# A change to a kernel

A Trainium2 kernel in raw Bass. Each change is traced through the code before it is run; then its result is given, and at the end why.

## The inputs

From the reference program:

~~~python
D_MODEL = 2048
BATCH = 1
SEQ = 256
DEPTH = 1
EPS = 1e-6
N_BRANCH = 3
BRANCH_WIDTH = D_MODEL // 4
SGU_GROUPS = 8
SGU_GROUP_DIM = BRANCH_WIDTH // SGU_GROUPS
SGU_CHUNK = 128
MOBA_HEADS = 8
MOBA_HEAD_DIM = BRANCH_WIDTH // MOBA_HEADS
MOBA_BLOCK = 256
MOBA_TOPK = 3
MOBA_QBLOCK = 64
POOL_WINDOWS = (2, 4, 8, 16)
POOL_GROUPS = 4
POOL_GROUP_DIM = BRANCH_WIDTH // POOL_GROUPS
IN_SPLIT_POINTS = tuple(BRANCH_WIDTH * i for i in range(1, 7))
IN_WIDTH = 6 * BRANCH_WIDTH + N_BRANCH * D_MODEL
D_FF = 11 * D_MODEL // 4
CONV_WIDTH = 3
N_MOD = 6
_first_inputs = first_inputs
_narrow_inputs = first_inputs
N_META = 16
MLA_HEADS = 16
Q_LORA = 512
KV_LORA = 512
QK_NOPE = 128
QK_ROPE = 64
V_HEAD = 128
ROPE_THETA = 10000.0
Q_BLOCK = 128
SSM_WIDTH = 1024
SSM_GROUP = 16
SSM_GROUPS = SSM_WIDTH // SSM_GROUP
SSM_STATE = 64
DT_MIN = 1e-3
DT_MAX = 1e-1
N_BRANCH_2 = 2
D_FF_2 = -(-8 * D_MODEL // (3 * 256)) * 256
OFF_Q = Q_LORA
OFF_KV = OFF_Q + KV_LORA
def setup_inputs(seed=0):
    out = dict(first_inputs(seed))
    for name, value in second_inputs(seed + 1).items():
        if name != "x":
            out[name + "_2"] = value
    return out
def setup_inputs(seed=0):
    import zlib
    import numpy as np
    out = dict(_drawn_inputs(seed))
    spreads = {}
    factors = {'meta_tokens_2': 8.0,
     'norm_mix_2': 8.0,
     'w_in_2': 4.114,
     'norm_q_2': 8.0,
     'w_q_up_2': 8.0,
     'norm_kv_2': 8.0,
     'w_kv_up_2': 7.282,
     'w_attn_proj_2': 7.275,
     'ssm_lambda_re_2': 64.0,
     'ssm_lambda_im_2': 64.0,
     'ssm_log_step_2': 64.0,
     'ssm_b_re_2': 64.0,
     'ssm_b_im_2': 64.0,
     'ssm_c_re_2': 64.0,
     'ssm_c_im_2': 64.0,
     'ssm_d_2': 5.05,
     'w_glu_val_2': 4.436,
     'w_glu_gate_2': 8.0,
     'w_out_2': 3.797,
     'norm_ffn_2': 64.0,
     'norm_final_2': 7.662}
    for name, (base, spread) in spreads.items():
        noise = np.random.default_rng([zlib.crc32(name.encode()), seed]).standard_normal(out[name].shape)
        drawn = base * np.exp(spread * noise) if base else spread * noise
        out[name] = __import__('jax').numpy.asarray(drawn.astype(out[name].dtype))
    for name, factor in factors.items():
        out[name] = (out[name] * factor).astype(out[name].dtype)
    return out
~~~

## The kernel

This version passes the check below. Parts that the changes do not touch are left out, as marked.

~~~python
from contextlib import ExitStack, contextmanager
import numpy as np
import concourse.bass as bass
from concourse import mybir
F32 = mybir.dt.float32
F32R = mybir.dt.float32r
ALU = mybir.AluOpType
ACT = mybir.ActivationFunctionType
AX = mybir.AxisListType
P = 128
D = 2048
KD = D // P
S = 256
TT = S // P
META = 16
L = S + META
C = 512
GK = 4
# ... lines 19 to 25 left out
HEADS2, NOPE, ROPE = 16, 128, 64
SCALE1 = DH1 ** -0.5
SCALE2 = (NOPE + ROPE) ** -0.5
LAT = 512
SSM = 1024
KS = SSM // P
# ... lines 32 to 72 left out
    def add(self, n=1):
        self.k += n
@contextmanager
def engine_loop(eng, times, *tallies):
    with eng.Fori(0, times) as i:
        for t, per in tallies:
            t.base, t.k, t.i, t.per = t.base + t.k, 0, i, per
        yield i
        for t, per in tallies:
            assert t.k == per, [(a.k, b) for a, b in tallies]
    for t, per in tallies:
        t.base, t.k, t.i = t.base + per * times, 0, None
class Chain:
    def __init__(self, eng, sem):
        self.eng, self.sem, self.t = eng, sem, Tally()
# ... lines 88 to 91 left out
def block_program(nc, a, out):
    with ExitStack() as ctx:
# ... lines 94 to 100 left out
        def sem(name):
            if name not in sems:
                sems[name] = ctx.enter_context(nc.semaphore(name))
            return sems[name]
        raw = at("w_raw", [P, 4, GK, C], 0)
        whi = at("w_hi", [P, 2, GK, C], 32, F32R)
        wlo = at("w_lo", [P, 2, GK, C], 48, F32R)
# ... lines 108 to 116 left out
        rope = small("rope_tab", [P, 2, 3, 32])
# ... lines 118 to 126 left out
        rsum = small("row_sum", [P, 4])
        rinv = small("row_inv", [P, 4])
        ssmd = small("ssm_d", [P, KS])
        tril = small("tril", [P, P])
        U = 87.8125
        assert pos[0] <= U, pos
        def u(name, shape, kb, dt=F32):
            return at(name, shape, U + kb, dt)
# ... lines 135 to 178 left out
        qlT = [u("qlT_hi", [P, 4, S], 98, F32R), u("qlT_lo", [P, 4, S], 102, F32R)]
# ... lines 180 to 184 left out
        X0 = 64 - U
# ... lines 186 to 205 left out
        knat = u("local_nat", [P, P], 96.25)
        tmp1, tmp2 = u("pool_tmp1", [P, 320], 96.75), u("pool_tmp2", [P, 320], 30.375)
        eyek = u("eye_local", [P, P], 117.75)
# ... lines 209 to 223 stand in the diff
        mxT = [u("mxT_hi", [P, KD, S], 66, F32R), u("mxT_lo", [P, KD, S], 82, F32R)]
        m2 = u("m2", [P, TT, D], 98)
        rowM = u("rowM", [P, D], 48)
        junk2 = u("junk2", [P, D], 64)
        junk3 = u("junk3", [P, D], 32)
        fin = u("fin", [P, TT, D], 0)
        rowF = u("rowF", [P, D], 16)
        acc = [ctx.enter_context(nc.psum_tensor(f"acc{i}", [P, 2, C], F32)) for i in range(2)]
# ... lines 232 to 239 left out
        tp_full, tp_hi = sem("tp_full"), sem("tp_hi")
# ... lines 241 to 251 left out
        def _(sp):
            def load(slot, src):
                sp.dma_start(raw[:, slot].rearrange("p k c -> p (k c)"), src).then_inc(raw_in[slot], 16)
# ... lines 255 to 258 left out
            with sp.Fori(1, N_FRONT // 4) as i:
                for j in range(4):
                    sp.wait_ge(ada_used, (i - 1) * 4 + j + 1)
                    load(j, row(a["ada_stream"], i * 4 + j))
            for j in range(4):
                sp.wait_ge(ada_used, N_FRONT - 3 + j)
                load(j, a["w_stream"][j])
            def load_ada(dst, slot, src):
                sp.dma_start(dst[slot][:].rearrange("p k c -> p (k c)"), src).then_inc(ada_in[slot], 16)
            for j in range(2):
                load_ada(ada1, j, a["ada_stream"][N_FRONT + j])
            with sp.Fori(0, 3) as i:
                for s in range(16):
                    sp.wait_ge(lo_made, i * 16 + s + 1)
                    load(s % 4, row(a["w_stream"], i * 16 + s + 4))
                    if s % 4 < 3:
                        r = s // 4 * 3 + s % 4
                        sp.wait_ge(mod_used, i * 12 + r + 1)
                        load_ada(ada1, r % 2, row(a["ada_stream"], i * 12 + r + N_FRONT + 2))
            for s in range(16):
                sp.wait_ge(lo_made, 48 + s + 1)
                load(s % 4, a["w_stream"][48 + s + 4])
                r = 36 + s // 4 * 3 + s % 4
                if s % 4 < 3 and r + 2 < A_IN:
                    sp.wait_ge(mod_used, r + 1)
                    load_ada(ada1, r % 2, a["ada_stream"][N_FRONT + r + 2])
            with sp.Fori(0, 5) as i:
                for j in range(4):
                    sp.wait_ge(lo_made, i * 4 + j + 65)
                    load(j, row(a["w_stream"], i * 4 + j + 68))
            sp.wait_ge(pe_used, G_IN1 + G_MERGE)
            for j in range(2):
                load_ada(ada2, j, a["ada_stream"][N_FRONT + A_IN + j])
            for s in range(G_OUT1):
                g_ = G_IN1 + G_MERGE + s
                sp.wait_ge(lo_made, g_ + 1)
                load(s % 4, a["w_stream"][g_ + 4])
                if s + 2 < A_OUT:
                    sp.wait_ge(mod_used, A_IN + s + 1)
                    load_ada(ada2, s % 2, a["ada_stream"][N_FRONT + A_IN + s + 2])
            def stream(g0, g1):
                with sp.Fori(0, (g1 - g0) // 4) as i:
                    for j in range(4):
                        sp.wait_ge(lo_made, i * 4 + (g0 + j + 1))
                        load(j, row(a["w_stream"], i * 4 + (g0 + j + 4)))
            def one(g_):
                sp.wait_ge(lo_made, g_ + 1)
# ... lines 306 to 308 left out
            for s in range(8):
                one(g_lat + 8 + s)
                if s % 4 == 3:
                    n = s // 4
                    sp.wait_ge(sem("u_nat"), n + 1)
                    sp.dma_start(a["u_dram"][:, 4 * n:4 * n + 4], uT[:, 4 * n:4 * n + 4]).then_inc(sem("u_out"), 16)
            sp.wait_ge(sem("u_out"), 32)
            sp.wait_ge(sem("latT"), 1)
# ... lines 317 to 320 left out
            for n in range(8):
                for s in range(4):
                    one(g_lat + 16 + 4 * n + s)
                sp.wait_ge(sem("g_act"), n + 1)
                sp.dma_start(a["g_dram"][n], gst[n % 2][:]).then_inc(sem("g_saved"), 16)
            def local(j):
                sp.wait_ge(sem("k_nat"), j + 1)
                sp.dma_start(a["k_dram"][j], knat[:]).then_inc(sem("k_out"), 16)
                sp.wait_ge(sem("k_out"), 16 * (j + 1))
                if j >= 2:
                    sp.wait_ge(sem("y_full"), j - 1)
                for k in range(CH4):
                    s0 = CH4 - 1 - k
                    w = (CH4 - s0) * 32
                    sp.dma_start(ml[j % 2][k * 32:(k + 1) * 32, :, s0 * 32:P],
                                 a["k_dram"][j].rearrange("(q c) w -> c q w", q=4)[:, :, 0:w]).then_inc(sem("ml_in"), 16)
            gh = G_BEFORE_HEADS
            one(gh)
            one(gh + 1)
            local(0)
            for j in range(KS):
                one(gh + 2 + 2 * j)
                one(gh + 3 + 2 * j)
# ... lines 344 to 350 stand in the diff
                                 ys[t * 32:(t + 1) * 32].rearrange("p (j q) c -> p j q c", q=4)[:, :, q]).then_inc(sem("y_out"), 16)
            sp.wait_ge(sem("y_out"), 256)
            sp.dma_start(ysn[:], a["y_dram"]).then_inc(sem("y_in"), 16)
            one(gh + 18)
            one(gh + 19)
            stream(gh + 20, N_GROUPS - 4)
            for t in range(TT):
                sp.wait_ge(sem("fin"), t + 1)
                sp.dma_start(out[0, t * P:(t + 1) * P], fin[:, t]).then_inc(sem("out"), 16)
            sp.wait_ge(sem("out"), 16 * TT)
        @block.gpsimd
        def _(pool):
# ... lines 363 to 365 left out
            def fetch(name, dst, src):
                pool.dma_start(dst, src).then_inc(sem("ld_" + name), 16)
# ... lines 368 to 456 left out
            rsqrt_mean(LAT, [(P, 0, 2)])
            rsqrt_mean(LAT, [(P, 3, 5), (META, 5, 6)])
            fetch("mask2", mask2[:], a["mask2"])
            pool.wait_ge(sem("latT"), 1)
            fetch("ssm_w", braw[:, 0], a["ssm_b_re"])
            fetch("ssm_w", braw[:, 1], a["ssm_b_im"])
# ... lines 463 to 468 stand in the diff
            pool.wait_ge(sem("u_out"), 32)
            g.memset(bsrc[:], 0.0)
            g.memset(ml[0][:], 0.0)
# ... lines 472 to 547 left out
            def table(j):
# ... lines 549 to 565 left out
                if j >= 2:
                    pool.wait_ge(sem("y_full"), j - 1)
# ... lines 568 to 572 left out
                halves(c5[b], 1, 5, ALU.subtract)
# ... lines 574 to 577 left out
                pv = [Pt[:, r, tiles].unsqueeze(3).to_broadcast([P, 4, NA4, NB4]) for r in range(2)]
                qv = [Qt[:, r, tiles].unsqueeze(2).to_broadcast([P, 4, NA4, NB4]) for r in range(2)]
                cmul((w[:, 0], w[:, 1]), pv, qv, tmp1[:, 0:4 * NCH].rearrange("p (q a e) -> p q a e", q=4, e=NB4))
                chain(g.tensor_copy(mgt[b][:, :, 1:NCH], mag4[:, tiles].unsqueeze(2).to_broadcast([P, 4, NCH - 1])))
                pool.sem_inc(sem("w_made"), 1)
            for j in range(KS):
# ... lines 584 to 590 stand in the diff
                if n >= 2:
                    pool.wait_ge(sem("g_used"), n - 1)
                fetch(f"gate{n % 2}", gbuf[n % 2][:], a["g_dram"][n])
            pool.wait_ge(sem("mixT"), 1)
            fetch("rowM", rowM[:], bc(a["norm_ffn"]))
            rsqrt_mean(D, [(P, 0, 2)])
# ... lines 597 to 600 left out
        def _(act):
            chain = Chain(act, sem("act_chain"))
            m, rounds, his = Tally(), Tally(), Tally()
            sc = nc.scalar
            def split():
# ... lines 606 to 610 left out
                sc.activation(whi[:, s % 2], raw[:, s % 4], ACT.Copy).then_inc(hi_made, 1)
                m.add()
            def turn_hi(dst, w=2 * S):
                act.wait_ge(tp_full, rounds.n + 1)
                sc.activation(dst, tp[rounds.slot % 2][:, 0:w], ACT.Copy).then_inc(tp_hi, 1)
                rounds.add()
            def turns_hi(dst, n):
                for k in range(n // 2):
                    turn_hi(dst[:, 2 * k:2 * k + 2, :].rearrange("p a b -> p (a b)"))
# ... lines 620 to 626 left out
            sc.activation(cond[:], cond[:], ACT.Silu).then_inc(sem("cond"), 1)
# ... lines 628 to 633 left out
            def in1(cn, func):
# ... lines 635 to 638 left out
                if func:
                    v = pg[:, bass.ds(cn, 1)].rearrange("p a t c -> p (a t c)")
                    sc.activation(v, v, func).then_inc(sem("p_act"), 1)
# ... lines 642 to 655 left out
            for k in range(4):
                act.wait_ge(sem("pool_y"), k + 1)
                chain(sc.activation(yp[:, k], ms[k % 2][:, S:2 * S], ACT.Copy, scale=pscale[:, k:k + 1]))
                sc.activation(y3T[0][:, 2, k], yp[:, k], ACT.Copy).then_inc(sem("yp_hi"), 1)
            units = Tally()
            def exps(sct, w):
                act.wait_ge(sem("max"), units.n + 1)
                s, f = units.slot % 2, units.slot % 4
                sc.activation(sct[:, s, 0:w], sct[:, s, 0:w], ACT.Exp, bias=nmax[:, f:f + 1],
                              accum_out=rsum[:, f:f + 1]).then_inc(sem("exp"), 1)
# ... lines 666 to 700 left out
            def up1(c, last=False):
# ... lines 702 to 712 left out
                sc.activation(zc[:, 0:2], zc[:, 0:2], ACT.Gelu_apprx_tanh).then_inc(sem("z_gelu"), 1)
# ... lines 714 to 716 left out
                sc.activation(hid[0][:, bass.ds(c * 2, 2), :], zc[:, 0:2], ACT.Copy).then_inc(sem("hid_hi"), 1)
# ... lines 718 to 742 left out
            sc.activation(krwh[:], krw[:], ACT.Copy).then_inc(sem("krw_hi"), 1)
# ... lines 744 to 753 left out
            squares(lambda k: kvlat[:META, 2], lambda k: latsq[:META, :], META, (5,)).then_inc(sem("ssq"), 1)
# ... lines 755 to 762 left out
            sc.activation(scol[:, 7], scol[:, 7], ACT.Sin).then_inc(sem("trig"), 1)
            sc.activation(scol[:, 8], scol[:, 8], ACT.Sin).then_inc(sem("trig"), 1)
# ... lines 765 to 775 left out
            def turn_copy(parts):
                act.wait_ge(tp_full, rounds.n + 1)
                t = tp[rounds.slot % 2]
                for dst, np_, c0, c1 in parts:
                    ins = sc.activation(dst, t[:np_, c0:c1], ACT.Copy)
                ins.then_inc(tp_free[rounds.slot % 2], 1)
                rounds.add()
            def q_copy(j):
                act.wait_ge(sem("qn_full"), j + 1)
                sc.activation(qnT[j % 2][:].rearrange("p h s -> p (h s)"), acc[0][:, 0], ACT.Copy).then_inc(sem("qn"), 1)
            def k_copy(j):
                act.wait_ge(sem("kn_full"), j + 1)
                sc.activation(knT[j % 2][:], acc[1][:, :, 0:L], ACT.Copy).then_inc(sem("kn"), 1)
# ... lines 789 to 796 stand in the diff
            def p_copy(n):
                w = (n % 2 + 1) * P
                turn_copy([(pT2[:, n % 2, 0:w], P, 0, w), (pT2[:META, n % 2, 2 * P:3 * P], META, 2 * P, 3 * P)])
            def unit_exp(n):
                exps(sc2, META + (n % 2 + 1) * P)
            act.wait_ge(sem("g_saved"), 16 * 8)
            q_copy(0)
            k_copy(0)
            split()
# ... lines 806 to 816 stand in the diff
                p_copy(0)
                if more:
                    split()
                unit_exp(2)
# ... lines 821 to 846 stand in the diff
                split()
            glu = Tally()
            with engine_loop(act, 2, (m, 8), (glu, 2)) as i:
                for j in range(2):
                    for _ in range(2):
                        split()
                    act.wait_ge(pe_used, m.n - 2)
                    sc.activation(gtmp[:, j], bank(0)[:], ACT.Sigmoid).then_inc(sem("glu_sig"), 1)
                    for _ in range(2):
                        split()
                    glu.add()
            turns_hi(mxT[0], KD)
# ... lines 859 to 865 left out
            def up2(c):
# ... lines 867 to 873 left out
                sc.activation(hid[0][:, bass.ds(c * 2, 2), :], zc[:, 0:2], ACT.Copy).then_inc(sem("hid_hi"), 1)
# ... lines 875 to 885 left out
        def _(dve):
            chain = Chain(dve, sem("dve_chain"))
            m, chunks, rounds, los, norms = Tally(), Tally(), Tally(), Tally(), Tally()
            v = nc.vector
            def split():
                s = m.slot
                dve.wait_ge(hi_made, m.n + 1)
                v.tensor_tensor(wlo[:, s % 2], raw[:, s % 4], whi[:, s % 2].bitcast(F32), ALU.subtract).then_inc(lo_made, 1)
# ... lines 894 to 901 left out
            def turn_lo(lo, hi, w=2 * S):
                dve.wait_ge(tp_hi, los.n + 1)
                v.tensor_tensor(lo, tp[rounds.slot % 2][:, 0:w], hi.bitcast(F32), ALU.subtract).then_inc(tp_free[rounds.slot % 2], 1)
                los.add()
                rounds.add()
            def turns_lo(dst, n):
                for k in range(n // 2):
                    lo, hi = (d[:, 2 * k:2 * k + 2, :].rearrange("p a b -> p (a b)") for d in (dst[1], dst[0]))
                    turn_lo(lo, hi)
            def turn_copy(parts):
                dve.wait_ge(tp_full, rounds.n + 1)
                t = tp[rounds.slot % 2]
                for dst, np_, c0, c1 in parts:
                    ins = v.tensor_copy(dst, t[:np_, c0:c1])
                ins.then_inc(tp_free[rounds.slot % 2], 1)
                rounds.add()
            def turned():
                for b in range(2):
                    dve.wait_ge(tp_free[b], rounds.on_bank(b))
# ... lines 921 to 958 left out
            def in1(cn, turn, jj, with_ada):
# ... lines 960 to 965 left out
                dve.wait_ge(sem(f"ld_brow{jj % 2}"), (turn + 1) * 16)
# ... lines 967 to 974 left out
            def mod_bias(c0, c1, total):
                dve.wait_ge(mod_sum, total)
                v.tensor_tensor(mcol[:, c0:c1], mcol[:, c0:c1], ms[0][:, 0:c1 - c0], ALU.add).then_inc(sem("mod_cols"), 1)
# ... lines 978 to 1008 left out
            for k in range(4):
                dve.wait_ge(sem("yp_hi"), k + 1)
                v.tensor_tensor(y3T[1][:, 2, k], yp[:, k], y3T[0][:, 2, k].bitcast(F32), ALU.subtract).then_inc(sem("yp_lo"), 1)
# ... lines 1012 to 1025 left out
            outs = Tally()
            def unit_out(parts, dst, src):
                f = outs.slot % 4
                if parts:
                    turn_copy(parts)
                else:
                    dve.wait_ge(sem("exp"), outs.n + 1)
                chain(v.reciprocal(rinv[:, f:f + 1], rsum[:, f:f + 1]))
                dve.wait_ge(sem("pv"), outs.n + 1)
                v.tensor_scalar(dst, src, rinv[:, f:f + 1], None, ALU.mult).then_inc(sem("o_free"), 1)
                outs.add()
            slopes = [2.0 ** (-(8.0 / HEADS1) * (h + 1)) for h in range(HEADS1)]
            for hp in range(4):
                turn_copy([(qkT[:, hp % 2].rearrange("p a b -> p (a b)"), P, 0, C)])
                def unit(n):
                    h, qt = divmod(n, 2)
# ... lines 1042 to 1044 left out
                for n in range(4):
                    h, qt = divmod(n, 2)
# ... lines 1047 to 1083 left out
            dve.wait_ge(acc_free, chunks.n)
# ... lines 1085 to 1100 left out
            def up1(c, last=False):
# ... lines 1102 to 1122 left out
                v.tensor_tensor(lo, zc[:, 0:2], hi.bitcast(F32), ALU.subtract).then_inc(sem("hid_lo"), 1)
# ... lines 1124 to 1141 left out
            dve.wait_ge(acc_free, chunks.n)
# ... lines 1143 to 1151 left out
            v.tensor_tensor(krwl[:], krw[:], krwh[:].bitcast(F32), ALU.subtract).then_inc(sem("krw_lo"), 1)
# ... lines 1153 to 1156 left out
            def rotate(dst, src, cos, sin, tmp):
                x1, x2 = half_of(src, 0), half_of(src, 1)
                chain(v.tensor_tensor(tmp[0], x1, cos, ALU.mult))
                chain(v.tensor_tensor(tmp[1], x2, sin, ALU.mult))
                chain(v.tensor_tensor(tmp[2], x2, cos, ALU.mult))
                chain(v.tensor_tensor(tmp[3], x1, sin, ALU.mult))
                chain(v.tensor_tensor(half_of(dst, 0), tmp[0], tmp[1], ALU.subtract))
                chain(v.tensor_tensor(half_of(dst, 1), tmp[2], tmp[3], ALU.add))
# ... lines 1165 to 1168 left out
            v.tensor_copy(krT[0:ROPE, :], ms[1][0:ROPE, 0:L]).then_inc(sem("kr_copied"), 1)
            dve.wait_ge(tp_full, rounds.n + 1)
# ... lines 1171 to 1212 left out
            def exp(dst, z):
# ... lines 1214 to 1268 left out
            def scans(j):
                mg = mgt[j % 2][:].rearrange("p q c -> p (q c)")
                for r in range(2):
                    ins = v.tensor_tensor_scan(zz[:, r].rearrange("p q c -> p (q c)"), mg,
                                               vv[:, r].rearrange("p q c -> p (q c)"), 0.0, ALU.mult, ALU.add)
                chain(ins)
            def rotate_out(j):
                if j:
                    dve.wait_ge(sem("y_full"), j)
                cs_ = slice(MCH - 1, NCH - 1)
# ... lines 1279 to 1284 left out
                chain(tt(t1, zr, wi, ALU.mult))
                tt(xx[:, 0], xx[:, 0], t0, ALU.subtract)
                chain(tt(xx[:, 1], xx[:, 1], t1, ALU.add))
# ... lines 1288 to 1304 stand in the diff
                dve.sem_inc(tp_free[rounds.slot % 2], 1)
                dve.sem_inc(sem("k_nat"), 1)
                rounds.add(1)
# ... lines 1308 to 1354 stand in the diff
                    dve.wait_ge(sem("ys_hi"), 1)
                    v.tensor_tensor(ysT[1][:].rearrange("p j (c t) -> p j c t", t=CH4), ysn[:].rearrange("p j t c -> p j c t"),
                                    ysT[0][:].rearrange("p j (c t) -> p j c t", t=CH4).bitcast(F32),
                                    ALU.subtract).then_inc(sem("ys_lo"), 1)
# ... lines 1359 to 1386 left out
            dve.wait_ge(acc_free, chunks.n)
# ... lines 1388 to 1395 left out
            with engine_loop(dve, FC // 2, (m, 8), (chunks, 2), (up2, 2), (chain.t, 2)) as i:
                for j in range(2):
# ... lines 1398 to 1404 left out
                    v.tensor_tensor(lo, zc[:, 0:2], hi.bitcast(F32), ALU.subtract).then_inc(sem("hid_lo"), 1)
# ... lines 1406 to 1414 left out
            dve.wait_ge(acc_free, chunks.n)
# ... lines 1416 to 1420 left out
        def _(pe):
            m, chunks, rounds = Tally(), Tally(), Tally()
            mm, tr = nc.tensor.matmul, nc.tensor.transpose
            def begin_chunk():
                if not chunks.early(2):
                    pe.wait_ge(acc_free, chunks.n - 1)
                b = bank(chunks.slot)
                chunks.add()
                return b
            def begin_group():
                pe.wait_ge(lo_made, m.n + 1)
                return m.slot % 2
            def end_group(ins):
                ins.then_inc(pe_used, 1)
                m.add()
            def three(o, sh, sl, mh, ml, start, stop, share=False):
                mm(o, sl, mh, start=start, stop=False, skip_group_check=share)
                mm(o, sh, ml, start=False, stop=False, skip_group_check=share)
                return mm(o, sh, mh, start=False, stop=stop, skip_group_check=share)
            def rows_chunk(xT, tiles, groups, off=0, k0=0, meta=None, hidden=None):
                b = begin_chunk()
                k = 0
                kt = sum(groups)
                for n in groups:
                    s = begin_group()
                    if hidden and k + n == kt:
                        pe.wait_ge(sem("hid_lo"), hidden)
                    for t in range(tiles):
                        for q in range(n):
                            c0 = off + t * P
                            ins = three(b[:, t], xT[0][:, k0 + k + q, c0:c0 + P], xT[1][:, k0 + k + q, c0:c0 + P],
                                        whi[:, s, q], wlo[:, s, q], k + q == 0, k + q == kt - 1)
                    if meta is not None:
                        for q in range(n):
                            ins = three(meta[0:META, :], xT[0][:, k + q, 0:META], xT[1][:, k + q, 0:META],
# ... lines 1456 to 1461 stand in the diff
                    s = begin_group()
                    for f in range(4):
                        for q in range(GK):
                            k = g * GK + q
                            ins = three(b[:, f], whi[:, s, q, f * P:(f + 1) * P], wlo[:, s, q, f * P:(f + 1) * P],
                                        xT[0][:, k], xT[1][:, k], k == 0 and f % 2 == 0, k == KD - 1, True)
                    end_group(ins)
            def turn(blocks):
                if not rounds.early(2):
                    pe.wait_ge(tp_free[rounds.slot % 2], rounds.on_bank(rounds.slot % 2))
                t = tp[rounds.slot % 2]
                for src, c in blocks:
                    n = src.shape[0]
                    w = int(np.prod(src.shape[1:]))
                    ins = tr(t[0:w, c:c + n], src, ident[0:n, 0:n])
                ins.then_inc(tp_full, 1)
                rounds.add()
            def turns(src, n):
                for k in range(n // 2):
                    turn([(src[:, t, (2 * k + q) * P:(2 * k + q + 1) * P], q * S + t * P) for q in range(2) for t in range(TT)])
            def turned():
                for b in range(2):
                    pe.wait_ge(tp_free[b], rounds.on_bank(b))
# ... lines 1485 to 1538 left out
            for k in range(4):
# ... lines 1540 to 1545 left out
                mm(ms[k % 2][:, S:2 * S], poolw[:, k], pooledT[:, k], start=True, stop=True).then_inc(sem("pool_y"), 1)
            pe.wait_ge(sem("yp_hi"), 4)
            pe.wait_ge(acc_free, chunks.n)
            units, outs = Tally(), Tally()
            for hp in range(4):
                turn([(pg[:, 2 + w_, t, hp * P:(hp + 1) * P], (2 * w_ + t) * P) for w_ in range(2) for t in range(TT)])
                turned()
                def scores(n):
                    h, qt = divmod(n, 2)
                    r0 = h * DH1
# ... lines 1556 to 1558 left out
                    mm(bk[:, 0:(qt + 1) * P], qkT[r0:r0 + DH1, hp % 2, qt],
                       qkT[r0:r0 + DH1, hp % 2, 2:3 + qt], start=True, stop=True).then_inc(sem("sc_full"), 1)
                    units.add()
                scores(0)
                for n in range(4):
                    h, qt = divmod(n, 2)
# ... lines 1565 to 1567 left out
                    pe.wait_ge(sem("exp"), outs.n + 1)
                    turn([(sc1[:, s, q * P:(q + 1) * P], q * P) for q in range(qt + 1)])
                    turned()
                    if not outs.early(2):
                        pe.wait_ge(sem("o_free"), outs.n - 1)
# ... lines 1573 to 1575 left out
                    ins.then_inc(sem("pv"), 1)
                    outs.add()
            pe.wait_ge(sem("o_free"), 16)
# ... lines 1579 to 1634 left out
            pe.wait_ge(acc_free, chunks.n - 1)
# ... lines 1636 to 1646 left out
            turned()
            def copied(r):
                pe.wait_ge(tp_free[r % 2], r // 2 + 1)
            def q_nope(j):
                s = begin_group()
                if j:
                    pe.wait_ge(sem("vn"), j)
                for h in range(2):
                    for q in range(GK):
                        ins = three(acc[0][:, 0, h * S:(h + 1) * S], whi[:, s, q, h * P:(h + 1) * P], wlo[:, s, q, h * P:(h + 1) * P],
                                    qlT[0][:, q], qlT[1][:, q], q == 0, q == GK - 1)
                ins.then_inc(sem("qn_full"), 1)
# ... lines 1659 to 1670 stand in the diff
                if j:
                    pe.wait_ge(sem("s_rot"), j)
                for h in range(2):
                    for q in range(GK):
                        ins = three(acc[1][:, h, 0:L], whi[:, s, q, h * P:(h + 1) * P], wlo[:, s, q, h * P:(h + 1) * P],
                                    kvT[0][:, q], kvT[1][:, q], q == 0, q == GK - 1)
                ins.then_inc(sem("kn_full"), 1)
            def v_rows(j):
                s = m.slot % 2
                pe.wait_ge(sem("qn"), j + 1)
                for t in range(TT):
                    for q in range(GK):
                        c0 = META + t * P
                        ins = three(acc[0][:, 0, t * S:(t + 1) * S], kvT[0][:, q, c0:c0 + P], kvT[1][:, q, c0:c0 + P],
                                    whi[:, s, q, 2 * P:4 * P], wlo[:, s, q, 2 * P:4 * P], q == 0, q == GK - 1)
                ins.then_inc(sem("v_full"), 1)
# ... lines 1687 to 1692 stand in the diff
                end_group(ins)
            def b_turns(j):
                pe.wait_ge(sem("tab_made"), j + 1)
                for r in range(2):
                    turn([(bsrc[:, r, q], q * P) for q in range(4)])
                return rounds.n - 1
            def local(j):
                pe.wait_ge(tp_free[rounds.slot % 2], rounds.on_bank(rounds.slot % 2))
                k = tp[rounds.slot % 2]
                for q in range(4):
                    for r in range(2):
# ... lines 1704 to 1713 stand in the diff
                bk = ms[n % 2]
                u_ = 4 * j + n
# ... lines 1716 to 1721 stand in the diff
                mm(bk[:, 0:w], qrT[j % 2][h * ROPE:(h + 1) * ROPE, qt * P:(qt + 1) * P],
# ... lines 1723 to 1744 stand in the diff
                pe.wait_ge(sem("kn"), j + 1)
                for r_ in range(2):
                    for q in range(4):
                        ins = mm(acc[1][:, r_, q * NCH:(q + 1) * NCH], bpT[:, r_, q], U2[:, 4 * j + q], start=True, stop=True)
                ins.then_inc(sem("s_full"), 1)
            def outputs(j):
                pe.wait_ge(sem("ml_in"), 64 * (j + 1))
                pe.wait_ge(sem("xs"), j + 1)
                for q in range(4):
                    o = acc[0][:, 1, q * OCH:(q + 1) * OCH]
                    mm(o, ml[j % 2][:, q], U2[:, 4 * j + q, MCH:NCH], start=True, stop=False)
# ... lines 1756 to 1762 stand in the diff
            q_rope(0)
            k_nope(0)
            v_rows(0)
# ... lines 1766 to 1778 stand in the diff
                if more:
                    q_rope(j + 1)
                r0 = p_turn(j, 0)
# ... lines 1782 to 1819 stand in the diff
                    rows_chunk(ysT, TT, [4] * 2)
            pe.wait_ge(sem("mix2"), 1)
            turns(mix2, KD)
            turned()
            with engine_loop(pe, 2, (m, 8), (chunks, 2)) as i:
                for _ in range(2):
                    rows_chunk(mxT, TT, [4] * 4)
            pe.wait_ge(sem("m2"), 1)
            turns(m2, KD)
            turned()
            up()
            down(2 * FC)
def kernel(**inputs):
# ... lines 1833 to 1848 left out
    def pairs(a_, b_, w=256):
        k = a_.shape[0]
        return np.stack([a_.reshape(k, -1, w), b_.reshape(k, -1, w)], 2).reshape(k, -1)
# ... lines 1852 to 1854 left out
        return [lst[i:i + n] for i in range(0, len(lst), n)]
    def flat(ll):
        return [x_ for l_ in ll for x_ in l_]
# ... lines 1858 to 1864 stand in the diff
              + interleave(groups(g["w_sgu_out"]), groups(g["w_moba_out"]), groups(g["w_pool_out"]))
              + groups(g["w_out"])
              + groups(pairs(w_up[:, :FF], w_up[:, FF:]))
              + groups(g["w_down"], DOWN_TILES)
              + groups(w_in2[:, :2 * LAT]) + groups(w_in2[:, off_u:])
              + interleave(groups(wq), groups(wkv))
# ... lines 1871 to 1878 left out
    feed = {"w_stream": np.stack(stream), "ada_stream": np.stack(groups(w_ada))}
# ... lines 1880 to 1885 left out
        feed[name] = g[name]
# ... lines 1887 to 1903 left out
    one = np.float32
# ... lines 1905 to 1911 left out
    dq = (tok[None] - tok[:, None]).astype(one)
    feed["dist"] = np.where(dq <= 0, dq, NEG).astype(one).reshape(TT, P, S).transpose(1, 0, 2)
    feed["tril"] = np.tril(np.ones((P, P), one))
    pos = np.arange(L)
    m2 = np.where(pos[None] <= tok[:, None] + META, 0.0, NEG).astype(one)
    feed["mask2"] = m2.reshape(TT, P, L).transpose(1, 0, 2)
    half = ROPE // 2
    freqs = (one(10000.0) ** (-np.arange(half, dtype=one) / one(half))).astype(one)
    ang = pos.astype(one)[:, None] * freqs[None]
    tab = np.zeros((P, 2, 3, half), one)
    for r, fn in enumerate((np.cos, np.sin)):
# ... lines 1923 to 1928 stand in the diff
    aps = {k: nc.dram_tensor(k, v.shape, F32, kind="ExternalInput").ap() for k, v in feed.items()}
    aps["x_dram"] = nc.dram_tensor("x_dram", (P, TT, D), F32, kind="Internal").ap()
    aps["u_dram"] = nc.dram_tensor("u_dram", (P, KS, CH4, NCH), F32, kind="Internal").ap()
    aps["g_dram"] = nc.dram_tensor("g_dram", (8, P, TT, C), F32, kind="Internal").ap()
    aps["k_dram"] = nc.dram_tensor("k_dram", (KS, P, P), F32, kind="Internal").ap()
    aps["y_dram"] = nc.dram_tensor("y_dram", (P, KS, CH4, OCH), F32, kind="Internal").ap()
    aps["mod_dram"] = nc.dram_tensor("mod_dram", (NMOD - 2, D), F32, kind="Internal").ap()
    out = nc.dram_tensor("out", (1, S, D), F32, kind="ExternalOutput").ap()
    block_program(nc, aps, out)
    res = run_bass_kernel_spmd(nc, [feed], core_ids=[0])
    return res.results[0]["out"]
~~~

## The check

Each version is built for the chip and then run in the instruction-level simulator with its race detector on. The run must end, and the outputs must be finite and agree with the reference within bounds. A version can fail by a data race, a semaphore race, a deadlock, NaN or inf, wrong values, a read of memory that it has not written, or a refusal by the build. The simulator fills memory that was never written with NaN and refuses most reads of bytes that still belong to an earlier tile. The race detector takes semaphore waits and drains, with what follows from them, as order. Queue order serves between TensorE's matmuls and transposes, except in the row-tile case below; on another engine it does not order a compute instruction's write after an earlier compute instruction's read, whatever the distance. It also counts as data races, when nothing orders them, two engines on one PSUM bank and 32-partition quadrant, reads included; two matmuls from different row tiles of one tiling mode into one bank and quadrant; and two Pool instructions in which different Q7 cores both read or both write the same 16 partitions, the cores being counted from each operand's start partition. A wait on an engine's compute instruction covers its earlier compute instructions. Most reads of SBUF or PSUM bytes last written under another tensor's name are refused, padding included.

## Change 1, to the kernel above

~~~diff
--- before.py
+++ after.py
@@ -209,15 +209,15 @@
         ysn = u("ys_nat", [P, KS, CH4, OCH], 66)
         gbuf = [u(f"gate_back{j}", [P, TT, C], 74 + 4 * j) for j in range(2)]
         ysT = [u("ysT_hi", [P, KS, S], 32, F32R), u("ysT_lo", [P, KS, S], 40, F32R)]
-        att2 = u("att2", [P, TT, D], 32)
+        attf = u("att_cols", [P, KD, S], 32)
         qnT = [u("qnT0", [P, 2, S], 48), u("qnT1", [P, 2, S], 66)]
-        qrn = u("q_rope", [P, TT, 2, ROPE], 50)
+        qrt = u("q_rope_tmp", [P, S], 50)
         qrT = [u("qrT0", [P, S], 51), u("qrT1", [P, S], 68)]
         knT = [u("knT0", [P, 2, L], 52), u("knT1", [P, 2, L], 69)]
         vn2 = [u("v2_0", [P, 3, 2 * NOPE], 54.25), u("v2_1", [P, 3, 2 * NOPE], 71.25)]
         sc2 = u("scores2", [P, 2, L], 57.25)
         pT2 = u("probsT2", [P, 2, 3 * P], 59.5)
-        qrt = u("q_rope_tmp", [P, 4, 4, 32], 62.5)
+        ropeT = [u("rope_cos", [P, S], X0 + 14.75), u("rope_sin", [P, S], 118.25)]
         attT = [u("attT_hi", [P, KD, S], 98, F32R), u("attT_lo", [P, KD, S], 8, F32R)]
         mix2 = u("mix2", [P, TT, D], 48)
         gtmp = u("glu_tmp", [P, 2, TT, C], 24)
@@ -344,7 +344,7 @@
                 if j + 1 < KS:
                     local(j + 1)
             sp.wait_ge(sem("gelu"), 1)
-            sp.wait_ge(sem("att"), 1)
+            sp.wait_ge(sem("head_free"), 2 * KS)
             for t in range(CH4):
                 for q in range(4):
                     sp.dma_start(a["y_dram"][q * 32:(q + 1) * 32, :, t],
@@ -463,6 +463,8 @@
             fetch("ssm_w", cc[:, 0], a["ssm_c_re"])
             fetch("ssm_w", cc[:, 1], a["ssm_c_im"])
             fetch("eyek", eyek[:], a["eyek"])
+            for r in range(2):
+                fetch("ropeT", ropeT[r][:], a["rope_cols"][:, r])
             lr, li, mag, sn, cs = (scol[:, j] for j in (0, 1, 4, 7, 8))
             t5, t6, t9, t10, t11, mag4 = (scol[:, j] for j in (5, 6, 9, 10, 11, 3))
             tt, ts = g.tensor_tensor, g.tensor_scalar
@@ -584,7 +586,7 @@
                 table(j)
             pool.wait_ge(sem("xs"), KS)
             pool.wait_ge(sem("y_full"), KS)
-            pool.wait_ge(sem("att"), 1)
+            pool.wait_ge(sem("head_free"), 2 * KS)
             pool.wait_ge(sem("g_saved"), 16 * 8)
             fetch("xre", x[:], a["x_dram"])
             for n in range(8):
@@ -789,8 +791,6 @@
             def v_copy(j):
                 act.wait_ge(sem("v_full"), j + 1)
                 sc.activation(vn2[j % 2][:, 0:2], acc[0][:, 0].rearrange("p (t d) -> p t d", t=2), ACT.Copy).then_inc(sem("vn"), 1)
-            def qr_copy(j):
-                turn_copy([(qrT[j % 2][:], P, 0, S)])
             def b_copy():
                 for r in range(2):
                     turn_copy([(bpT[:, r].rearrange("p q c -> p (q c)"), P, 0, C)])
@@ -806,11 +806,18 @@
             v_copy(0)
             b_copy()
             rounds.add(1)
-            qr_copy(0)
             split()
+            def head_copy(e):
+                act.wait_ge(sem("head_out"), e + 1)
+                sc.activation(attf[:, e], acc[0][:, 1, 0:S], ACT.Copy).then_inc(sem("head_free"), 1)
+            def att_hi(p):
+                act.wait_ge(sem("head_free"), 4 * (p + 1))
+                sc.activation(attT[0][:, 4 * p:4 * p + 4], attf[:, 4 * p:4 * p + 4], ACT.Copy).then_inc(sem("att_hi"), 1)
             for j in range(KS):
                 more = j + 1 < KS
                 unit_exp(0)
+                if j:
+                    head_copy(2 * j - 1)
                 if more:
                     q_copy(j + 1)
                 unit_exp(1)
@@ -821,26 +828,30 @@
                 if more:
                     k_copy(j + 1)
                 p_copy(1)
+                unit_exp(3)
                 if more:
                     v_copy(j + 1)
-                unit_exp(3)
+                head_copy(2 * j)
                 p_copy(2)
                 if more:
                     b_copy()
                     rounds.add(1)
-                    qr_copy(j + 1)
                 act.wait_ge(sem("y_full"), j + 1)
                 sc.activation(ys[:, 4 * j:4 * j + 4].rearrange("p q c -> p (q c)"), acc[0][:, 1, 0:4 * OCH], ACT.Copy).then_inc(sem("y_cp"), 1)
                 p_copy(3)
                 if more:
                     split()
+                else:
+                    for p in range(3):
+                        att_hi(p)
+            head_copy(2 * KS - 1)
+            att_hi(3)
             act.wait_ge(sem("y_cp"), KS)
-            turns_hi(attT[0], KD)
             sc.activation(ys[:], ys[:], ACT.Gelu_apprx_tanh).then_inc(sem("gelu"), 1)
             for _ in range(8):
                 split()
             act.wait_ge(sem("y_in"), 16)
-            act.wait_ge(sem("att_turned"), 1)
+            act.wait_ge(sem("att_lo"), 4)
             sc.activation(ysT[0][:].rearrange("p j (c t) -> p j c t", t=CH4), ysn[:].rearrange("p j t c -> p j c t"),
                           ACT.Copy).then_inc(sem("ys_hi"), 1)
             for _ in range(8):
@@ -1288,17 +1299,14 @@
                 dve.sem_inc(sem("xs"), 1)
             def q_rotate(j):
                 dve.wait_ge(pe_used, G_BEFORE_HEADS + 2 * j + 1)
-                qsrc = acc[0][:, 1, 0:2 * P].rearrange("p (t h d) -> p t h d", t=2, d=ROPE)
-                cosb, sinb = (rope[:, r, 0:2].unsqueeze(2).to_broadcast([P, 2, 2, 32]) for r in range(2))
-                rotate(qrn[:], qsrc, cosb, sinb,
-                       [qrt[:, q].rearrange("p (t h) d -> p t h d", h=2) for q in range(4)])
-                dve.sem_inc(sem("q_rope"), 1)
+                v.tensor_tensor(qrt[:], acc[0][:, 1, S:2 * S], ropeT[1][:], ALU.mult)
+                chain(v.tensor_tensor(qrT[j % 2][:], acc[0][:, 1, 0:S], ropeT[0][:], ALU.mult))
+                v.tensor_tensor(qrT[j % 2][:], qrT[j % 2][:], qrt[:], ALU.add).then_inc(sem("q_rope"), 1)
             def meta_v(j):
                 dve.wait_ge(pe_used, G_BEFORE_HEADS + 2 * j + 2)
                 v.tensor_copy(vn2[j % 2][:META, 2], acc[0][:META, 1, 2 * P:4 * P]).then_inc(sem("vm"), 1)
             def local_nat(j):
-                dve.wait_ge(tp_full, rounds.n + 3)
-                rounds.add(2)
+                dve.wait_ge(tp_full, rounds.n + 1)
                 if j:
                     dve.wait_ge(sem("k_out"), 16 * j)
                 chain(v.scalar_tensor_tensor(knat[:], eyek[:], ssmd[:, j:j + 1], tp[rounds.slot % 2][:, 0:P], ALU.mult, ALU.add))
@@ -1308,47 +1316,48 @@
             def unit(n):
                 w = META + (n % 2 + 1) * P
                 softmax_in(sc2, w, SCALE2, mask2[:, n % 2, 0:w], None, ms[n % 2])
-            def head_out(j, n):
-                h, qt = divmod(n, 2)
-                unit_out(None, att2[:, qt, (2 * j + h) * P:(2 * j + h + 1) * P], acc[0][:, 1, 0:P])
+            def scale(j, n):
+                w, f = META + (n % 2 + 1) * P, n % 4
+                dve.wait_ge(sem("exp"), 16 + 4 * j + n + 1)
+                chain(v.reciprocal(rinv[:, f:f + 1], rsum[:, f:f + 1]))
+                v.tensor_scalar(sc2[:, n % 2, 0:w], sc2[:, n % 2, 0:w], rinv[:, f:f + 1], None, ALU.mult).then_inc(sem("p2_scaled"), 1)
+            dve.wait_ge(sem("ld_ropeT"), 32)
             q_rotate(0)
             split()
             meta_v(0)
+            rounds.add(2)
             local_nat(0)
-            rounds.add(1)
             split()
             for j in range(KS):
                 more = j + 1 < KS
                 unit(0)
                 rotate_in(j)
+                scale(j, 0)
                 unit(1)
-                scans(j)
                 if more:
                     q_rotate(j + 1)
+                scans(j)
+                scale(j, 1)
                 unit(2)
                 if more:
                     split()
                 rotate_out(j)
-                head_out(j, 0)
+                scale(j, 2)
                 unit(3)
-                head_out(j, 1)
+                rounds.add(3)
                 if more:
                     meta_v(j + 1)
-                rounds.add(3)
-                if more:
+                    rounds.add(2)
                     local_nat(j + 1)
-                    rounds.add(1)
-                head_out(j, 2)
-                head_out(j, 3)
+                scale(j, 3)
                 rounds.add(1)
                 if more:
                     split()
-            dve.sem_inc(sem("ssm_done"), 1)
-            dve.wait_ge(sem("o_free"), outs.n)
-            dve.sem_inc(sem("att"), 1)
-            turns_lo(attT, KD)
-            turned()
-            dve.sem_inc(sem("att_turned"), 1)
+            dve.wait_ge(sem("y_full"), KS)
+            for p in range(4):
+                dve.wait_ge(sem("att_hi"), p + 1)
+                k = slice(4 * p, 4 * p + 4)
+                v.tensor_tensor(attT[1][:, k], attf[:, k], attT[0][:, k].bitcast(F32), ALU.subtract).then_inc(sem("att_lo"), 1)
             for n in range(4):
                 b = finish()
                 if n == 1:
@@ -1456,6 +1465,14 @@
                                         whi[:, s, q], wlo[:, s, q], k + q == 0, k + q == kt - 1)
                     k += n
                     end_group(ins)
+            def rows_group(b, xT, g):
+                s = begin_group()
+                for t in range(TT):
+                    for q in range(GK):
+                        k = g * GK + q
+                        ins = three(b[:, t], xT[0][:, k, t * P:(t + 1) * P], xT[1][:, k, t * P:(t + 1) * P],
+                                    whi[:, s, q], wlo[:, s, q], k == 0, k == KD - 1)
+                end_group(ins)
             def cols_chunk(xT):
                 b = begin_chunk()[:].rearrange("p a (b s) -> p (a b) s", s=S)
                 for g in range(KD // GK):
@@ -1659,12 +1676,13 @@
             def q_rope(j):
                 s = m.slot % 2
                 if j:
-                    pe.wait_ge(sem("o_free"), OUT0 + 4 * (j - 1))
+                    pe.wait_ge(sem("head_free"), 2 * (j - 1))
                     pe.wait_ge(sem("y_cp"), j - 1)
-                for t in range(TT):
+                for r in range(2):
                     for q in range(GK):
-                        ins = three(acc[0][:, 1, t * P:(t + 1) * P], qlT[0][:, q, t * P:(t + 1) * P], qlT[1][:, q, t * P:(t + 1) * P],
-                                    whi[:, s, q, 2 * P:3 * P], wlo[:, s, q, 2 * P:3 * P], q == 0, q == GK - 1)
+                        c0 = (2 + r) * P
+                        ins = three(acc[0][:, 1, r * S:(r + 1) * S], whi[:, s, q, c0:c0 + P], wlo[:, s, q, c0:c0 + P],
+                                    qlT[0][:, q], qlT[1][:, q], q == 0, q == GK - 1)
                 end_group(ins)
             def k_nope(j):
                 s = begin_group()
@@ -1687,6 +1705,8 @@
             def v_meta(j):
                 s = m.slot % 2
                 pe.wait_ge(sem("q_rope"), j + 1)
+                if j:
+                    pe.wait_ge(sem("head_free"), 2 * j - 1)
                 for q in range(GK):
                     ins = three(acc[0][0:META, 1, 2 * P:4 * P], kvT[0][:, q, 0:META], kvT[1][:, q, 0:META],
                                 whi[:, s, q, 2 * P:4 * P], wlo[:, s, q, 2 * P:4 * P], q == 0, q == GK - 1)
@@ -1704,10 +1724,6 @@
                         ins = mm(k[q * 32:(q + 1) * 32, 0:P], bsrc[:, r, q, 0:32], c5[j % 2][:, r, q, 0:P], start=r == 0, stop=r == 1)
                 ins.then_inc(tp_full, 1)
                 rounds.add()
-            def q_turn(j):
-                pe.wait_ge(sem("q_rope"), j + 1)
-                turn([(qrn[:, t].rearrange("p a b -> p (a b)"), t * P) for t in range(TT)])
-                return rounds.n - 1
             def scores(j, n):
                 h, qt = divmod(n, 2)
                 w = META + (qt + 1) * P
@@ -1716,6 +1732,7 @@
                 if n == 0:
                     pe.wait_ge(sem("qn"), j + 1)
                     pe.wait_ge(sem("kn"), j + 1)
+                    pe.wait_ge(sem("q_rope"), j + 1)
                 if u_ >= 2:
                     pe.wait_ge(sem("max"), MAX0 + u_ - 1)
                 mm(bk[:, 0:w], qnT[j % 2][:, h, qt * P:(qt + 1) * P], knT[j % 2][:, h, 0:w], start=True, stop=False)
@@ -1723,22 +1740,22 @@
                    krT[h * ROPE:(h + 1) * ROPE, 0:w], start=False, stop=True).then_inc(sem("sc_full"), 1)
             def p_turn(j, n):
                 qt, s = n % 2, n % 2
-                pe.wait_ge(sem("exp"), MAX0 + 4 * j + n + 1)
+                pe.wait_ge(sem("p2_scaled"), 4 * j + n + 1)
                 turn([(sc2[:, s, META + q * P:META + (q + 1) * P], q * P) for q in range(qt + 1)]
                      + [(sc2[:, s, 0:META], 2 * P)])
                 return rounds.n - 1
-            def pv(j, n, r):
-                h, qt = divmod(n, 2)
-                s = n % 2
-                copied(r)
-                if n == 0:
+            def pv(j, h, r0, r1):
+                copied(r0)
+                copied(r1)
+                if h == 0:
                     pe.wait_ge(sem("vn"), j + 1)
                     pe.wait_ge(sem("vm"), j + 1)
-                o = acc[0][:, 1, 0:P]
-                for q in range(qt + 1):
-                    mm(o, pT2[:, s, q * P:(q + 1) * P], vn2[j % 2][:, q, h * P:(h + 1) * P], start=q == 0, stop=False)
-                mm(o, pT2[:META, s, 2 * P:3 * P], vn2[j % 2][:META, 2, h * P:(h + 1) * P],
-                   start=False, stop=True).then_inc(sem("pv"), 1)
+                d = slice(h * P, (h + 1) * P)
+                o = acc[0][:, 1, 0:S]
+                mm(o.rearrange("p (t s) -> p t s", t=2), vn2[j % 2][:, 0, d], pT2[:, :, 0:P], start=True, stop=False)
+                mm(o[:, P:S], vn2[j % 2][:, 1, d], pT2[:, 1, P:2 * P], start=False, stop=False)
+                mm(o.rearrange("p (t s) -> p t s", t=2), vn2[j % 2][:META, 2, d], pT2[:META, :, 2 * P:3 * P],
+                   start=False, stop=True).then_inc(sem("head_out"), 1)
             def states(j, r):
                 copied(r - 1)
                 copied(r)
@@ -1756,7 +1773,7 @@
                     for r_ in range(2):
                         ins = mm(o, c5[j % 2][:, r_, q, 32:160], xx[:, r_, q], start=False, stop=r_ == 1)
                 ins.then_inc(sem("y_full"), 1)
-            MAX0, OUT0 = 16, 16
+            MAX0 = 16
             pe.wait_ge(acc_free, chunks.n)
             pe.wait_ge(sem("u_in"), 256)
             q_nope(0)
@@ -1766,13 +1783,14 @@
             v_meta(0)
             rb = b_turns(0)
             local(0)
-            rq = q_turn(0)
             pe.wait_ge(sem("vm"), 1)
             for j in range(KS):
                 more = j + 1 < KS
-                copied(rq)
                 scores(j, 0)
                 states(j, rb)
+                if j:
+                    pe.wait_ge(sem("y_cp"), j)
+                    pv(j - 1, 1, r2, r3)
                 if more:
                     q_nope(j + 1)
                 scores(j, 1)
@@ -1782,38 +1800,32 @@
                 scores(j, 2)
                 if more:
                     k_nope(j + 1)
-                if more:
-                    pe.wait_ge(sem("q_rope"), j + 2)
-                else:
-                    pe.wait_ge(sem("o_free"), OUT0 + 4 * j)
-                    pe.wait_ge(sem("y_cp"), j)
-                pv(j, 0, r0)
                 r1 = p_turn(j, 1)
                 scores(j, 3)
                 if more:
                     v_rows(j + 1)
-                pe.wait_ge(sem("o_free"), OUT0 + 4 * j + 1)
-                pv(j, 1, r1)
+                    pe.wait_ge(sem("q_rope"), j + 2)
+                else:
+                    pe.wait_ge(sem("head_free"), 2 * j)
+                pv(j, 0, r0, r1)
                 r2 = p_turn(j, 2)
-                pe.wait_ge(sem("o_free"), OUT0 + 4 * j + 2)
                 if more:
                     v_meta(j + 1)
                     rb = b_turns(j + 1)
                     local(j + 1)
-                    rq = q_turn(j + 1)
                     pe.wait_ge(sem("vm"), j + 2)
-                pv(j, 2, r2)
-                pe.wait_ge(sem("o_free"), OUT0 + 4 * j + 3)
+                pe.wait_ge(sem("head_free"), 2 * j + 1)
                 outputs(j)
                 r3 = p_turn(j, 3)
-                pe.wait_ge(sem("y_cp"), j + 1)
-                pv(j, 3, r3)
-            pe.wait_ge(sem("att"), 1)
-            turns(att2, KD)
-            turned()
-            with engine_loop(pe, 2, (m, 8), (chunks, 2)) as i:
-                for _ in range(2):
-                    rows_chunk(attT, TT, [4] * 4)
+            pe.wait_ge(sem("y_cp"), KS)
+            pv(KS - 1, 1, r2, r3)
+            pe.wait_ge(sem("head_free"), 2 * KS)
+            for n in range(4):
+                b = begin_chunk()
+                for g in range(4):
+                    if n == 0:
+                        pe.wait_ge(sem("att_lo"), g + 1)
+                    rows_group(b, attT, g)
             pe.wait_ge(sem("ys_lo"), 1)
             with engine_loop(pe, 2, (m, 8), (chunks, 4)) as i:
                 for _ in range(4):
@@ -1858,7 +1870,7 @@
     w_up, w_in2 = g["w_up"], g["w_in_2"]
     wq = g["w_q_up_2"].reshape(LAT, HEADS2 // 2, 2, NOPE + ROPE)
     wq = np.concatenate([wq[..., :NOPE].reshape(LAT, HEADS2 // 2, -1), wq[..., NOPE:].reshape(LAT, HEADS2 // 2, -1),
-                         np.zeros((LAT, HEADS2 // 2, P), wq.dtype)], -1).reshape(LAT, -1)
+                         np.roll(wq[..., NOPE:], ROPE // 2, -1).reshape(LAT, HEADS2 // 2, -1)], -1).reshape(LAT, -1)
     wkv = g["w_kv_up_2"].reshape(LAT, HEADS2 // 2, 2, 2, NOPE).transpose(0, 1, 3, 2, 4).reshape(LAT, -1)
     off_kr, off_u = 2 * LAT, 2 * LAT + ROPE
     stream = (groups(g["w_in"])
@@ -1923,6 +1935,9 @@
         v = fn(ang.astype(np.float64)).astype(one)
         tab[:, r, 0], tab[:, r, 1], tab[:META, r, 2] = v[META:META + P], v[META + P:], v[:META]
     feed["rope"] = tab
+    angT = ang[META:].T.astype(np.float64)
+    feed["rope_cols"] = np.stack([np.tile(np.cos(angT), (4, 1)),
+                                  np.tile(np.concatenate([-np.sin(angT), np.sin(angT)]), (2, 1))], 1).astype(one)
     feed["eyek"] = np.concatenate([np.tile(np.eye(32, dtype=one), (4, 1)), np.zeros((P, P - 32), one)], 1)
     nc = bacc.Bacc("TRN2", target_bir_lowering=False, num_devices=1)
     feed = {k: np.ascontiguousarray(v) for k, v in feed.items()}
~~~

### Trace

1. Hunks in order.
- Tensors: `att2` becomes `attf` [P,16,256] at 32. `qrn` goes. `qrt` becomes [P,S] at 50. `ropeT` is added at X0+14.75 and 118.25.
- SP and Pool: waits on `att` become `head_free` 16. Pool fetches `ropeT`.
- ACT: `qr_copy` goes. `head_copy` and `att_hi` arrive. `unit_exp(3)` moves before `v_copy`.
- DVE: `q_rotate` is rewritten, `scale` replaces `head_out`, the round counts change, `ssm_done`, `att` and `att_turned` go, and `att_lo` is made directly.
- PE: `rows_group` is added, `q_rope` makes two column products, `v_meta` gains a wait, `q_turn` goes, `pv` is per head, and the final turns go.
- Host: rolled rope weights fill the zero columns. `rope_cols` is fed.

2. Space. `ropeT[1]` starts at 87.8125+118.25 = 206.0625 KiB, exactly where `eyek` ends (117.75+0.5). It ends at 207.0625 KiB = 212032 bytes, against about 208 KiB by the Trainium skill's SBUF page. `ropeT[0]` is at absolute 78.75 to 79.75 KiB. Its neighbours are in left-out lines. The later `xre` fetch follows `head_free` 16, after the last `q_rotate`. `qrt` covers 50-51 and `qrT0` 51-52, with no overlap.

3. Rope values. For i<32 the roll by 32 gives x2, multiplied by -sin; for i>=32 it gives x1, multiplied by +sin. That equals x1·cos−x2·sin and x2·cos+x1·sin. Columns are 256+128+128 = 512, and `c0=(2+r)*P` picks 256 and 384. The cos table is tiled 32·4 = 128 rows and sin 64·2 = 128. The rows (h,d) match `qrT[h*ROPE:...]`. `ang[META:]` is the token range. Agrees.

4. `q_rotate` hazards. The third instruction reads `qrt` and `qrT`. The chain wait sits on the second instruction and covers the first. Each instruction has at most one PSUM input. Is `qrT[(j+1)%2]` still being read by `scores(j-1,3)`? The wait on `pe_used` for `q_rope(j+1)` is later on PE and covers it. Rewriting `qrt` a trip later follows several chain waits. `ld_ropeT` 32 is the total of both DMAs.

5. Bank acc[0][:,1], trip j=0. `q_rope(0)`, DVE read, `v_meta(0)` after `q_rope` 1, DVE read, PE waits `vm` 1. Then `q_rope(1)` needs `head_free` 0 and `y_cp` 0. `pv(0,0)` waits `q_rope` 2, so DVE has finished. ACT copies, giving `head_free` 1. `v_meta(1)` waits `2*1-1` = 1. `outputs(0)` follows `vm` 2 and `head_free` 1. `y_cp` 1 precedes `pv(0,1)`, placed in trip 1. `q_rope(2)` waits `head_free` 2. Trip j=4: `q_rope(5)` waits `head_free` 8 (after `head_copy(7)`) and `y_cp` 4. Trip 7: `pv(7,0)` waits 14, `outputs(7)` waits 15, `pv(7,1)` waits `y_cp` 8, and the final chunks wait 16. Every change of engine on this bank has a wait.

6. `pv` arithmetic. The output is [d, (t s)]. Token tile 0 starts both query tiles over 256 columns, tile 1 adds to columns 128:256 only, and the META rows add to both. Only the first has `start=True`, so set bits make the others accumulate. The middle matmul covers part of an open group, all within the started columns. `pT2[:,0]` columns 128:256 are never read, since `pT2[:, 1, P:2*P]` is used there. `pT2[:META,:,2P:3P]` is written by both copies. `attf[:,2j+h]` has features on partitions, the layout that `rows_group` wants as xT.

7. Is `pT2` overwritten early? `p_copy(2)` follows `head_copy(2j)`, which waits for `pv(j,0)`. `p_copy(0)` of the next trip follows `head_copy(2j+1)`, the wait for `pv(j,1)`. Both orders hold. `vn2[(j+1)%2]` is written by `v_copy(j+1)` after `v_full` from `v_rows(j+1)`, later on PE than `pv(j-1,1)`; `meta_v` likewise through `pe_used`.

8. `sc2` slots. `scale(j,0)` waits exp 16+4j+1; `p_turn` waits `p2_scaled` 4j+1. Unit 2 reuses slot 0: `scores(j,2)` comes after `p_turn(j,0)` on PE, so any `sc_full` wait in the left-out `softmax_in` covers the transpose's read and, behind `p2_scaled`, the scale. `scores(j,3)` follows `r1`, and the next trip's first two follow `r2` and `r3`. `rinv[f]` and `rsum[f]` recur four units later, behind the same chains. Normalising before PV gives the same value.

9. Rounds. Initially PE makes b, b, local = 3; ACT 2+1; DVE 2 plus one inside `local_nat` = 3. A full trip on PE: p0, p1, p2, b, b, local, p3 = 7. ACT: 1+1+1+2+1+1 = 7. DVE: 3+2+1+1 = 7. Last trip: PE 4, ACT 4, DVE 3+1 = 4. The eight transposes of `att2` vanish on all three. Can `copied` be met by another increment? PE's next use of a bank waits on `tp_free` for the previous one, so no.

10. Deadlock, a full trip. DVE unit0 → ACT exp0 → scale0. PE: scores0, states, `pv(j-1,1)` (needs `y_cp` j and `r3` copied, both from ACT's previous trip), `q_nope`, scores1. ACT `head_copy(2j-1)`, `q_copy`. DVE unit1, then `q_rotate` after `q_rope(j+1)`, whose `head_free` 2j has arrived. ACT exp1 → scale1. PE `p_turn0` → scores2 → unit2 → exp2 → scale2. PE `k_nope` needs `s_rot` from `rotate_in`, already issued. `p_turn1` → scores3 → unit3 → exp3. PE `v_rows`, `pv(j,0)`; ACT `v_copy`, `head_copy(2j)`. PE `p_turn2`, `v_meta`, b turns, local; ACT `p_copy2` and `b_copy` free the banks; DVE `meta_v`, `local_nat`, `scale3`. PE `outputs`, `p_turn3`; ACT y copy, `p_copy3`. The splits need q(j+1) used (before `p_turn0`) and k(j+1) used (`v_meta`). No cycle appears.

11. `attT` starts earlier. `att_hi(0)` writes 98-102 in trip 7, over `qlT_hi`. Its last reader `q_rope(7)` was in trip 6, and ACT has waited `y_full` 8. `att_hi(p)` waits `head_free` 4, 8, 12, 16; ACT itself has issued 15 before p=0..2 and the sixteenth before p=3, so it cannot block. `attT[1]` at 8-24 is written after `y_full` 8 and `att_hi`; what remains, `pv(7,1)`, reads 59.5-62.5 and 71.25-74.25 only. `ysT` at 32-48 covers `attf`: ACT waits `att_lo` 4, DVE's low write waits `ys_hi`. `ysn` at 66-74 covers `vn2_1`: SP waits `head_free` 16.

12. Final product. Four chunks of four groups match the old 16 groups and 4 chunks. `att_lo` g+1 covers k slices 4g..4g+3, and DVE has waited `att_hi` first. acc[1] was last read by `rotate_in(7)`, before `scale(7,·)`, hence before `head_free` 16. `start=k == 0`, `stop=k == 15`, with t in separate banks.

13. Removed signals. `att` and `att_turned` have every printed wait replaced. `ssm_done` has no printed waiter; a left-out line cannot be judged. Pool already waits `xs` and `y_full`, which cover that work.

14. Weighing: no fault follows from the printed lines. The riskiest new access is `pv` into acc[0][:,1] shared with DVE and ACT, closed by `pe.wait_ge(sem("q_rope"), j + 2)`, the `head_free` waits and the `y_cp` waits. The unseen neighbours of `ropeT[0]` leave some doubt. The forecast is that the version should pass.

Verdict before the run: it passes the check (chance of passing: 83 in 100).

### Result

The version passed the check. It also gave the right result on a Trainium2 chip.

## Why change 1 passed

A near version failed with a data race:

~~~text
PsumBankConflict: PSUM bank conflict (core 0): Activation READ(acc0) and the earlier PE WRITE(acc0) both use PSUM bank 1, partitions 0-31, and nothing orders them: the earlier instruction is PE instruction #10978 and engine Activation is only synchronized with PE instructions through #10960.
Prior Instruction I-12584 :  PE Matmult out=[dt.float32@acc0_set+512:[[1024, 128], [1, 512]]] in=[dt.float32r@w_hi_50_set+512:[[4096, 128], [1, 512]], dt.float32r@attT_hi_188_set+384:[[4096, 128], [1, 128]]] start_tensor_calc=False stop_tensor_calc=False tile_size=(128, 128) tile_position=(0, 0) 
[cut]
~~~

From that version to this one:

~~~diff
--- before.py
+++ after.py
@@ -1820,4 +1820,5 @@
             pe.wait_ge(sem("y_cp"), KS)
             pv(KS - 1, 1, r2, r3)
+            pe.wait_ge(sem("head_free"), 2 * KS)
             for n in range(4):
                 b = begin_chunk()
~~~

The riskiest place is the handover of `acc[0][:, 1]` after the last trip. `pv(KS - 1, 1, r2, r3)` writes it, `head_copy(2 * KS - 1)` reads it on ScalarE, and the output chunks then write both banks of an `acc` pair.

The other waits there do not cover that read. Beyond VectorE's wait for `y_full` 8, which `outputs(7)` gives before `pv(7,1)`, `att_lo` 1 needs only `att_hi` 1, hence `head_free` 4, and ScalarE issues `att_hi(0)` before the last `head_copy`. The line that closes it is `pe.wait_ge(sem("head_free"), 2 * KS)`, since the sixteenth increment sits on that copy.

The near version lacks only this line. Its message names a PE write to `acc0` bank 1 from `w_hi` +512 and `attT_hi` +384. That is group 0, q=1, t=1 of a `rows_group`. PE #10978 is unordered with an Activation read synchronised only through #10960. That read is likely `head_copy(2 * KS - 1)`; the printed part does not identify it.

The rule comes from the check and the Trainium skill's PSUM page: two engines on one bank and quadrant need an order, and on the chip the page reports `PSUM_COLLISION`. The near version on a chip: not run.

The trace in hindsight. The forecast was right. Step 5 decided it: "the final chunks wait 16" closes the handover that the near version leaves open. Step 14 ranked `pv` and `q_rope` `j + 2` higher and did not single out this wait.

Step 9 is false in "The eight transposes of `att2` vanish": `turns(att2, KD)` made eight rounds of four blocks, 32 transposes. The round balance still holds.

Step 10 on `s_rot` coming from `rotate_in`, and step 12 on `acc[1]` being last read by `rotate_in(7)`, rest on left-out lines. Step 8 leans on the unseen `softmax_in`.

The pass settles for the check the doubts about the neighbours of `ropeT[0]` and about `ssm_done`. The one chip run shows only a right result.

To carry over. When work is split so that its first part may start on an early signal such as `att_lo` 1, check that for every PSUM bank it writes some wait covers the last reader, directly or through other waits, because the data wait may cover only earlier pieces.
